# A change to a kernel

A Trainium2 kernel in Tile. Each change is traced through the code before it is run; then its result is given, and at the end why.

## The inputs

From the reference program:

~~~python
D_MODEL = 2048
BATCH = 1
SEQ = 256
DEPTH = 1
DEC_BATCH = 8
DEC_SEQ = 4
PAST_LEN = 2048
PAGE_SIZE = 128
CONV_DIM = D_MODEL // 2
CONV_GROUPS = 8
CONV_WIDTH = 3
SG_DIM = D_MODEL // 2
SG_GROUPS = 8
SG_HEAD = SG_DIM // SG_GROUPS
CHUNK = 128
D_FF = -(-8 * D_MODEL // (3 * 256)) * 256
N_MOD = 6
EPS = 1e-6
IN_SPLITS = (CONV_DIM, CONV_DIM, CONV_DIM, SG_DIM, SG_DIM, D_MODEL, D_MODEL)
IN_COLS = sum(IN_SPLITS)
kernel_name = "hybrid_shortconv_gmlp_decoder_step"
_drawn_inputs = setup_inputs
def setup_inputs(seed: int = 0) -> dict:
    key = jax.random.key(seed)
    ks = jax.random.split(key, 24)
    nrm = lambda k, shape, scale: jax.random.normal(k, shape, jnp.float32) * scale
    L = DEPTH
    return {
        "x_prompt": nrm(ks[0], (BATCH, SEQ, D_MODEL), 1.0),
        "x_sample": nrm(ks[1], (DEC_BATCH, DEC_SEQ, D_MODEL), 1.0),
        "state_conv": nrm(ks[2], (L, DEC_BATCH, CONV_WIDTH - 1, CONV_DIM), 1.0),
        "c_prompt": nrm(ks[3], (BATCH, D_MODEL), 1.0),
        "c_sample": nrm(ks[4], (DEC_BATCH, D_MODEL), 1.0),
        "g_mix": 1.0 + nrm(ks[5], (L, D_MODEL), 0.02),
        "g_ffn": 1.0 + nrm(ks[6], (L, D_MODEL), 0.02),
        "w_ada": nrm(ks[7], (L, D_MODEL, N_MOD * D_MODEL), 0.5 * D_MODEL ** -0.5),
        "b_ada": nrm(ks[8], (L, N_MOD * D_MODEL), 0.02),
        "w_in": nrm(ks[9], (L, D_MODEL, IN_COLS), D_MODEL ** -0.5),
        "w_conv": nrm(ks[10], (L, CONV_WIDTH, CONV_DIM), CONV_WIDTH ** -0.5),
        "g_v": 1.0 + nrm(ks[11], (L, SG_DIM), 0.02),
        "w_sg": nrm(ks[12], (L, SG_GROUPS, CHUNK, CHUNK), CHUNK ** -0.5),
        "b_sg": 1.0 + nrm(ks[13], (L, SG_GROUPS, CHUNK), 0.02),
        "w_pa": nrm(ks[14], (L, CONV_DIM, D_MODEL), CONV_DIM ** -0.5),
        "w_pb": nrm(ks[15], (L, SG_DIM, D_MODEL), SG_DIM ** -0.5),
        "w_out": nrm(ks[16], (L, D_MODEL, D_MODEL), D_MODEL ** -0.5),
        "w_ffn_in": nrm(ks[17], (L, D_MODEL, 2 * D_FF), D_MODEL ** -0.5),
        "w_ffn_out": nrm(ks[18], (L, D_FF, D_MODEL), D_FF ** -0.5),
        "g_final": 1.0 + nrm(ks[19], (D_MODEL,), 0.02),
    }
def setup_inputs(seed=0):
    import zlib
    import numpy as np
    out = dict(_drawn_inputs(seed))
    spreads = {}
    factors = {'g_ffn': 8.0, 'g_v': 7.889, 'b_sg': 24.519, 'g_final': 8.369}
    for name, (base, spread) in spreads.items():
        noise = np.random.default_rng([zlib.crc32(name.encode()), seed]).standard_normal(out[name].shape)
        drawn = base * np.exp(spread * noise) if base else spread * noise
        out[name] = __import__('jax').numpy.asarray(drawn.astype(out[name].dtype))
    for name, factor in factors.items():
        out[name] = (out[name] * factor).astype(out[name].dtype)
    return out
~~~

## The kernel

This version passes the check below.

~~~python
import numpy as np
import concourse.bass as bass
from concourse import mybir
F32 = mybir.dt.float32
F32R = mybir.dt.float32r
BF16 = mybir.dt.bfloat16
ALU = mybir.AluOpType
AF = mybir.ActivationFunctionType
P = 128
D = 2048
T = 288
TP = 256
TU = T + 10
NB = 8
NS = 4
NC = 9
DFF = 5632
SLOTS = 92
RAW = 7
SEG = 4
SPB = 4
GK = 0.7978845608028654
GC = 0.044715
EPS = 1e-6
C_BADA, C_GMIX, C_SEL, C_SELK, C_ID, C1_END = np.cumsum([0, 96, 16, 36, 18, 128]).tolist()
C_GFFN, C_GFIN, C_WCONV, C_STATE, C_MASK, C_MASKS, C2_END = np.cumsum([0, 16, 16, 24, 128, 128, 32]).tolist()
ADA_UNITS = [
    ("aA", (16, 16, 0, 0), 2, 4),
    ("aC", (18, 18, 2, 2), 3, 2),
    ("aD", (21, 21, 5, 5), 3, 2),
    ("aE", (24, 28, 8, 12), 4, 1),
    ("a2", (32, 36, 40, 44), 4, 1),
    ("a3", (48, 52, 56, 60), 4, 1),
    ("a4", (64, 68, 72, 76), 4, 1),
    ("a5", (80, 84, 88, 92), 4, 1),
]
TB = (0, 128, 160)
ROOTLESS = 32
LATER = 48
XCUT = (0, 2, 6, 10, 14, 16)
STREAMS = {
    "wA": (0, 2, 8),
    "wB": (2, 3, 4),
    "wX": (5, 3, 4),
    "wC": (2, 6, 2),
    "wD": (8, 8, 2),
    "pa": (0, 8, 2),
    "pb": (0, 8, 2),
    "wo": (0, 16, 1),
    "fk": (0, 4, 4),
    "fi": (0, 16, 1),
    "f0": (0, 11, 1),
    "f1": (11, 11, 1),
    "f2": (22, 11, 1),
    "f3": (33, 11, 1),
}
def decoder_kernel(tc, d):
    nc = tc.nc
    from contextlib import ExitStack
    with ExitStack() as es:
        def pool(name, bufs=1, **kw):
            return es.enter_context(tc.tile_pool(name=name, bufs=bufs, **kw))
        pc = pool("const")
        pw = pool("wstream")
        pslot = pool("slots", SLOTS)
        ptmp = pool("tmp", 5)
        pps = pool("psum", 4, space=bass.MemoryType.PSUM)
        with tc.manual_schedule(engines={nc.tensor.engine}):
            _body(tc, nc, d, pc, pw, pslot, ptmp, pps)
def _body(tc, nc, d, pc, pw, pslot, ptmp, pps):
    ids = [0]
    def nm(s):
        ids[0] += 1
        return f"{s}_{ids[0]}"
    def const(name, shape, dt=F32):
        return pc.tile(shape, dt, tag=name, name=name)
    def slot(dt=F32, shape=(P, T)):
        return pslot.tile(list(shape), dt, tag="s", name=nm("s"), padded_shape=[P, TU])
    def tmp(n=T):
        return ptmp.tile([P, n], F32, tag="t", name=nm("t"), padded_shape=[P, TU])
    def psmain():
        return pps.tile([P, 512], F32, tag="main", name=nm("pm"), bufs=4)
    def psmisc():
        return pps.tile([P, 512], F32, tag="misc", name=nm("px"), bufs=3)
    V, A, G, PE, SY = nc.vector, nc.scalar, nc.gpsimd, nc.tensor, nc.sync
    ct = const("ct", [P, 16, NC])
    A.dma_start(ct, d["c"])
    cp1 = const("cp1", [P, C1_END])
    A.dma_start(cp1, d["cpack1"])
    cp = const("cp", [P, C2_END])
    bada = cp1[:, C_BADA : C_BADA + 96]
    gmix = cp1[:, C_GMIX : C_GMIX + 16]
    gffn = cp[:, C_GFFN : C_GFFN + 16]
    gfin = cp[:, C_GFIN : C_GFIN + 16]
    wconv = cp[:, C_WCONV : C_WCONV + 24].rearrange("p (m k) -> p m k", k=3)
    state = cp[:, C_STATE : C_STATE + 128].rearrange("p (m b k) -> p m b k", m=8, k=2)
    ident = cp1[:, C_ID : C_ID + 128]
    mask = cp[:, C_MASK : C_MASK + 128]
    masks = cp[:, C_MASKS : C_MASKS + 32]
    sel = cp1[:, C_SEL : C_SEL + 36]
    selk = cp1[:, C_SELK : C_SELK + 18]
    x = const("x", [P, 16, T])
    def load_x(i):
        a, b = XCUT[i : i + 2]
        SY.dma_start(x[:, a:b, :], d["x"][:, a:b, :])
    ones = const("ones", [P, P])
    V.memset(ones, 1.0)
    mhalf = const("mhalf", [P, 16])
    V.memset(mhalf, -0.5)
    cs = const("cs", [P, 16, 32])
    V.memset(cs, 0.0)
    ctt = const("ctt", [P, 16, NC])
    A.activation(ctt, ct, AF.Tanh, scale=0.5)
    V.scalar_tensor_tensor(ctt, ctt, 1.0, ct, ALU.add, ALU.mult)
    V.tensor_scalar(cs[:, :, :NC], ctt, 0.5, None, ALU.mult)
    mod = const("mod", [P, 96, NC])
    gm1 = const("gm1", [P, 16, NC])
    gm2 = const("gm2", [P, 16, NC])
    zout = const("zout", [P, 8, 18])
    class SquareSum:
        def __init__(self):
            self.acc, self.last = None, None
        def add(self, a):
            q = tmp() if self.last is not None else ptmp.tile([P, T], F32, tag="acc", name=nm("acc"), bufs=1)
            A.activation(q, a, AF.Square)
            if self.last is not None:
                if self.acc is None:
                    self.acc = self.last
                else:
                    V.tensor_tensor(self.acc, self.acc, self.last, ALU.add)
            self.last = q
    def token_rstd(ss, n, half=False, gaps=None):
        got = {}
        steps = [lambda: sums(got, ss, 0), lambda: sums(got, ss, 3), lambda: roots(got, n, half)]
        for f, gap in zip(steps, gaps or (0, 0, 0)):
            if gaps:
                later(f, gap)
            else:
                f()
        return got
    def sums(got, ss, c):
        if c == 0:
            got["ps"] = psmisc()
        square_sum(got["ps"], ss.last if c else ss.acc, c, True, True)
    def square_sum(ps, a, c, first, last):
        for tb, o in enumerate(TB):
            PE.matmul(
                ps[:, c + tb : c + tb + 1],
                a[:, o : o + 128],
                ones[:, 0:1],
                start=first,
                stop=last,
                skip_group_check=True,
            )
    def roots(got, n, half, both=True):
        ps = got["ps"]
        r = got["r"] = ptmp.tile([P, 3], F32, tag="r", name=nm("r"), bufs=2)
        e = ptmp.tile([P, 3], F32, tag="e", name=nm("e"), bufs=2)
        V.tensor_scalar(e, ps[:, 0:3], 1.0 / n, EPS, ALU.mult, ALU.add)
        if both:
            V.scalar_tensor_tensor(e, ps[:, 3:6], 1.0 / n, e, ALU.mult, ALU.add)
        G.tensor_tensor(r, e, mhalf[:, 0:3], ALU.pow)
        if half:
            V.tensor_scalar(r, r, 0.5, None, ALU.mult)
    def rstd_bcast(got):
        r = got["r"]
        ps = psmisc()
        for tb in range(3):
            a = 0 if tb < 2 else 96
            PE.matmul(
                ps[:, TB[tb] + a : TB[tb] + 128],
                r[a:, tb : tb + 1].to_broadcast([P - a, P]),
                ident[a:, a:],
                start=True,
                stop=True,
            )
        return ps[:, :T]
    def triple(out, w, a, first, last):
        (wh, wl), (ah, al) = w, a
        PE.matmul(out, wh, ah, start=first, stop=False)
        PE.matmul(out, wh, al, start=False, stop=False)
        lh = PE.matmul(out, wl, ah, start=False, stop=last)
        since[0] += 1
        return lh
    pending, since = [], [0]
    def later(f, gap=0):
        if not pending:
            since[0] = 0
        pending.append((f, gap))
    def drain(force=False):
        while pending and (force or since[0] >= pending[0][1]):
            since[0] = 0
            pending.pop(0)[0]()
    def sam(ap):
        return ap.rearrange("p (b s) -> p b s", s=NS)
    def bc4(ap):
        return ap.unsqueeze(2).to_broadcast([P, NB, NS])
    def split(a, n=T):
        hi = slot(F32R, (P, n))
        A.copy(hi, a)
        lo = slot(F32R, (P, n))
        V.tensor_tensor(lo, a, hi.bitcast(F32), ALU.subtract)
        return hi, lo
    def normed(kt, rb):
        t = slot()
        V.tensor_tensor(t, x[:, kt, :], rb, ALU.mult)
        return t
    def modulate(ks, get, gm, sh0, out):
        hs, his = {}, {}
        def affine(k, t):
            h = tmp()
            hi = slot(F32R)
            A.activation(
                h[:, :TP], t[:, :TP], AF.Identity, bias=mod[:, sh0 + k, 0:1], scale=gm[:, k, 0:1]
            )
            V.tensor_tensor(sam(h[:, TP:]), sam(t[:, TP:]), bc4(gm[:, k, 1:]), ALU.mult)
            V.tensor_tensor(sam(h[:, TP:]), sam(h[:, TP:]), bc4(mod[:, sh0 + k, 1:]), ALU.add)
            A.copy(hi, h)
            hs[k], his[k] = h, hi
        def finish_(k):
            lo = slot(F32R)
            V.tensor_tensor(lo, hs[k], his[k].bitcast(F32), ALU.subtract)
            out[k] = (his[k], lo)
        ts = {}
        n = len(ks)
        for i in range(n + 2):
            if i < n:
                ts[i] = get(ks[i])
            if 1 <= i <= n:
                affine(ks[i - 1], ts.pop(i - 1))
            if i >= 2:
                finish_(ks[i - 2])
    def residual(m, ps, gt0):
        t = tmp()
        V.tensor_tensor(sam(t[:, TP:]), sam(ps[:, TP:T]), bc4(mod[:, gt0 + m, 1:]), ALU.mult)
        V.scalar_tensor_tensor(x[:, m, :TP], ps[:, :TP], mod[:, gt0 + m, 0:1], x[:, m, :TP], ALU.mult, ALU.add)
        V.tensor_tensor(x[:, m, TP:], t[:, TP:], x[:, m, TP:], ALU.add)
    def gelu2(a):
        q = tmp()
        A.activation(q, a, AF.Square)
        V.tensor_scalar(q, q, GC, 1.0, ALU.mult, ALU.add)
        V.tensor_tensor(q, q, a, ALU.mult)
        A.activation(q, q, AF.Tanh, scale=GK)
        V.scalar_tensor_tensor(a, q, 1.0, a, ALU.add, ALU.mult)
    class Step:
        defer = False
        raw = None
        parts = None
    class Ada(Step):
        cur = {}
        def __init__(self, unit, blk):
            self.name, self.fb, self.nq, self.nk = unit
            self.blk = blk
        def load(self):
            self.ks = 2 if self.fb[0] == self.fb[1] else 1
            n = self.nk * 512 * self.nq // self.ks
            self.raw = pw.tile([P, n], F32, tag="raw", name=nm("raw"), bufs=RAW, padded_shape=[P, 2048])
            w = 1024 if self.name == "aA" else n
            for o in range(0, n, w):
                SY.dma_start(self.raw[:, o : o + w], d[self.name][self.blk][:, o : o + w])
        def split(self):
            pass
        half = None
        def run(self):
            w, ks = self.nq * 128, self.ks
            if self.blk == 0:
                Ada.cur[self.name] = pps.tile([P, 512], F32, tag="ada", name=nm("ada"), bufs=1)
            acc = Ada.cur[self.name]
            for k in range(self.nk // ks):
                if self.half and 2 * k * ks == self.nk:
                    self.half()
                for j in range(4):
                    kt = self.blk * self.nk + k * ks + j % ks
                    o = (k * 4 + j) * w
                    PE.matmul(
                        acc[32 * j : 32 * j + 32, :w],
                        cs[:, kt, :],
                        self.raw[:, o : o + w],
                        start=(kt < ks),
                        stop=(kt >= 16 - ks),
                        tile_position=(0, 32 * j),
                        skip_group_check=True,
                    )
            if (self.blk + 1) * self.nk == 16 and not self.defer:
                self.tail()
        def tail(self, gap=3):
            w, ks, acc = self.nq * 128, self.ks, Ada.cur[self.name]
            ev = ptmp.tile([P, 512], F32, tag="ev", name=nm("ev"), bufs=1)
            A.copy(ev[:, :w], acc[:, :w])
            def rest():
                ps = psmisc()
                sl, ng = (sel, 4) if ks == 1 else (selk, 2)
                c = ng * NC
                for q in range(self.nq):
                    PE.matmul(ps[:, c * q : c * q + c], ev[:, 128 * q : 128 * q + 128], sl, start=True, stop=True)
                pv = ps[:, : c * self.nq].rearrange("p (q j i) -> p q j i", j=ng, i=NC)
                for j in range(ng):
                    f, nq = self.fb[j * ks], self.nq
                    V.tensor_tensor(
                        mod[:, f : f + nq, :],
                        pv[:, :, j, :],
                        bada[:, f : f + nq].unsqueeze(2).to_broadcast([P, nq, NC]),
                        ALU.add,
                    )
            if gap:
                later(rest, gap)
            else:
                rest()
    class Blk(Step):
        def __init__(self, name, idx, rhs, sink):
            self.name, self.idx, self.rhs, self.sink = name, idx, rhs, sink
            self.k0, self.nk, self.nm = STREAMS[name]
        def load(self):
            n = self.nk * self.nm * 128
            self.raw = pw.tile([P, n], F32, tag="raw", name=nm("raw"), bufs=RAW, padded_shape=[P, 2048])
            for a in range(0, n, self.cut or n):
                e = min(n, a + (self.cut or n))
                SY.dma_start(self.raw[:, a:e], d[self.name][self.idx][:, a:e])
        cut, width, outer = None, T, False
        def split(self, most=99):
            n = self.nk * self.nm
            nseg = -(-n // SEG)
            per = -(-n // nseg)
            self.parts = self.parts or []
            for s in range(len(self.parts), n, per):
                if most == 0:
                    return
                most -= 1
                e = min(n, s + per)
                w = (e - s) * 128
                hi = pw.tile([P, w], F32R, tag="hi", name=nm("hi"), bufs=SPB, padded_shape=[P, SEG * 128])
                A.copy(hi, self.raw[:, s * 128 : e * 128])
                lo = pw.tile([P, w], F32R, tag="lo", name=nm("lo"), bufs=SPB, padded_shape=[P, SEG * 128])
                V.tensor_tensor(lo, self.raw[:, s * 128 : e * 128], hi.bitcast(F32), ALU.subtract)
                for i in range(e - s):
                    self.parts.append((hi[:, i * 128 : i * 128 + 128], lo[:, i * 128 : i * 128 + 128]))
        def run(self):
            if self.outer:
                return self.run_outer()
            for j in range(self.nm):
                ps = psmain()
                for k in range(self.nk):
                    triple(
                        ps[:, : self.width], self.parts[j * self.nk + k], self.rhs(self.k0 + k), k == 0, k == self.nk - 1
                    )
                    if k < self.nk - 1:
                        drain()
                self.sink(self.idx * self.nm + j, ps)
                drain()
        def run_outer(self):
            pss = [psmain() for _ in range(self.nm)]
            h = self.nk // 2
            for k0 in (0, h):
                for j, ps in enumerate(pss):
                    for k in range(k0, k0 + h):
                        triple(ps[:, :T], self.parts[j * self.nk + k], self.rhs(self.k0 + k), k == 0, k == self.nk - 1)
            for j, ps in enumerate(pss):
                self.sink(self.idx * self.nm + j, ps)
            drain()
    class KBlk(Blk):
        def run(self):
            if self.idx == 0:
                S["kps"] = [psmain() if j else psmisc() for j in range(self.nm)]
            nb = 16 // self.nk
            for k in range(self.nk):
                ah, al = self.rhs(self.idx * self.nk + k)
                first, last = self.idx + k == 0, self.idx == nb - 1 and k == self.nk - 1
                for j in range(self.nm):
                    ps = S["kps"][j]
                    self.last = triple(ps[:, :TU], self.parts[k * self.nm + j], (ah, al), first, last)
                    if not last:
                        drain()
            if self.idx == nb - 1:
                drain(True)
                for j, ps in enumerate(S.pop("kps")):
                    self.sink(j, ps)
    class Do(Step):
        def __init__(self, f, gap=0):
            self.f, self.gap = f, gap
        def load(self):
            pass
        split = load
        def run(self):
            self.f()
    units = {u[0]: u for u in ADA_UNITS}
    def ada(name):
        u = units[name]
        return [Ada(u, b) for b in range(16 // u[3])]
    S = {}
    wb = const("wb", [P, 288], BF16)
    G.memset(wb, 1.0)
    idle = psmain()
    def warm(n):
        for _ in range(n):
            PE.matmul(idle[:, :T], wb[:, :P], wb, start=True, stop=True)
    def squares1():
        qs = []
        for i in range(4):
            q = pw.tile([P, 2048], F32, tag="raw", name=nm("q"), bufs=RAW)
            qs.append(q)
        def part_of(q, o, n):
            return q[:, o * T : (o + n) * T].rearrange("p (k t) -> p k t", t=T)
        q0, q4 = part_of(qs[3], 2, 2), part_of(qs[3], 0, 2)
        q1, q2, q3 = (part_of(q, 0, 4) for q in qs[:3])
        for i, q in enumerate((q0, q1, q2, q3, q4)):
            a, b = XCUT[i : i + 2]
            A.activation(q, x[:, a:b, :], AF.Square)
        V.tensor_tensor(q1[:, 0:2], q1[:, 0:2], q0, ALU.add)
        V.tensor_tensor(q1, q1, q2, ALU.add)
        V.tensor_tensor(q1, q1, q3, ALU.add)
        S["sq"] = [q1[:, i] for i in range(4)] + [q4[:, i] for i in range(2)]
    def sums1():
        got = S["r1"] = {"ps": psmisc()}
        qs = S.pop("sq")
        for i, q in enumerate(qs):
            for tb, o in enumerate(TB):
                PE.matmul(
                    got["ps"][:, tb : tb + 1],
                    q[:, o : o + 128],
                    ones[:, 0:1],
                    start=i + tb == 0,
                    stop=False,
                    skip_group_check=True,
                )
        roots(got, D, False, False)
    def norm1():
        ps = rstd_bcast(S["r1"])
        S["rb1"] = ptmp.tile([P, T], F32, tag="rb", name=nm("rb"), bufs=1)
        A.copy(S["rb1"], ps)
        mk_h1(0, 2, False).run()
    h1, xe = {}, {}
    def mk_xe():
        gm_of(0, 2)
        for k in range(2):
            a = tmp(TU)
            hi = slot(F32R, (P, TU))
            V.memset(a[:, T + NC :], 0.0)
            A.activation(a[:, :TP], x[:, k, :TP], AF.Copy, scale=gm1[:, k, 0:1])
            V.tensor_tensor(sam(a[:, TP:T]), sam(x[:, k, TP:]), bc4(gm1[:, k, 1:]), ALU.mult)
            V.tensor_copy(a[:, T : T + NC], mod[:, k, :])
            A.copy(hi, a)
            lo = slot(F32R, (P, TU))
            V.tensor_tensor(lo, a, hi.bitcast(F32), ALU.subtract)
            xe[k] = (hi, lo)
    def gm_of(k0, k1):
        V.scalar_tensor_tensor(
            gm1[:, k0:k1, :],
            mod[:, 16 + k0 : 16 + k1, :],
            1.0,
            gmix[:, k0:k1].unsqueeze(2).to_broadcast([P, k1 - k0, NC]),
            ALU.add,
            ALU.mult,
        )
    def mk_h1(k0, k1, gm=True):
        def f():
            if gm:
                gm_of(k0, k1)
            modulate(range(k0, k1), lambda k: normed(k, S["rb1"]), gm1, 0, h1)
        return Do(f)
    part, raws = {}, {}
    def sinkA(m, ps):
        t = slot(shape=(P, TU) if m < ROOTLESS else (P, T))
        part[m] = t[:, :T]
        w = T
        if m < ROOTLESS:
            raws[m], w = t, TU
        if m % 2:
            A.copy(t[:, :w], ps[:, :w])
        else:
            V.tensor_copy(t[:, :w], ps[:, :w])
    def rescale(m0, m1):
        def f():
            for m in range(m0, m1):
                t = raws.pop(m)
                G.tensor_tensor(t[:, :T], t[:, :T], S["rb1"], ALU.mult)
                A.activation(t[:, :TP], t[:, :TP], AF.Identity, bias=t[:, T : T + 1])
                V.tensor_tensor(sam(t[:, TP:T]), sam(t[:, TP:T]), bc4(t[:, T + 1 : T + NC]), ALU.add)
        return Do(f, None)
    def sinkB(m, ps):
        V.tensor_tensor(part[m], ps[:, :T], part[m], ALU.add)
    ya, yb, u2 = {}, {}, {}
    vn, wsg = {}, {}
    def sinkD(m, ps):
        a = part[m]
        V.tensor_tensor(a, ps[:, :T], a, ALU.add)
        if 32 <= m < 40:
            gelu2(a)
            if m == 32:
                S["accv"] = SquareSum()
            S["accv"].add(a)
        elif 24 <= m < 32:
            gelu2(a)
            u2[m - 24] = a
        elif m >= 40:
            A.activation(a, a, AF.Tanh, scale=0.5)
        elif m >= 16:
            mix_conv(m - 16)
    def mix_conv(j):
        b, c, hc = part.pop(j), part.pop(8 + j), part.pop(16 + j)
        z = tmp()
        V.tensor_tensor(z, c, hc, ALU.mult)
        V.tensor_copy(zout[:, j, 0:2], z[:, TP - 2 : TP])
        V.tensor_copy(zout[:, j, 2:].rearrange("p (b k) -> p b k", k=2), sam(z[:, TP:])[:, :, 2:])
        zs = ptmp.tile([P, NB, 6], F32, tag="zs", name=nm("zs"), bufs=2)
        V.tensor_copy(zs[:, :, 0:2], state[:, j])
        V.tensor_copy(zs[:, :, 2:], sam(z[:, TP:]))
        o = tmp()
        w = [wconv[:, j, k : k + 1] for k in range(3)]
        V.tensor_scalar(o[:, :TP], z[:, :TP], w[2], None, ALU.mult)
        V.scalar_tensor_tensor(o[:, 1:TP], z[:, : TP - 1], w[1], o[:, 1:TP], ALU.mult, ALU.add)
        V.scalar_tensor_tensor(o[:, 2:TP], z[:, : TP - 2], w[0], o[:, 2:TP], ALU.mult, ALU.add)
        os = sam(o[:, TP:])
        V.tensor_scalar(os, zs[:, :, 2:], w[2], None, ALU.mult)
        V.scalar_tensor_tensor(os, zs[:, :, 1:5], w[1], os, ALU.mult, ALU.add)
        V.scalar_tensor_tensor(os, zs[:, :, 0:4], w[0], os, ALU.mult, ALU.add)
        V.tensor_tensor(o, o, b, ALU.mult)
        ya[j] = split(o)
        if j == 7:
            SY.dma_start(d["o_z"], zout)
    def v_stats():
        S["rv"] = token_rstd(S["accv"], 4096, True, (1, 1, 0))
        S["gv"] = []
        for i in range(4):
            t = slot(shape=(P, 256))
            SY.dma_start(t, d["gv"][:, 256 * i : 256 * i + 256])
            S["gv"].append(t)
    def v_transpose():
        def one(i, tb):
            def f():
                rv = S["rv"]["r"]
                o = 96 if tb == 2 else 0
                ps = psmisc()
                for q in range(2):
                    a = part[32 + 2 * i + q]
                    PE.transpose(ps[:, 128 * q : 128 * q + 128], a[:, TB[tb] : TB[tb] + 128], ident)
                t = slot(shape=(P, 256))
                V.scalar_tensor_tensor(
                    t[o:], ps[o:, :256], rv[o:, tb : tb + 1], S["gv"][i][o:], ALU.mult, ALU.mult
                )
                vn[tb, i] = t
                if tb == 1:
                    SY.dma_start(d["o_vp"][:, 256 * i : 256 * i + 256], t)
                if tb == 2:
                    SY.dma_start(d["o_vs"][:, 256 * i : 256 * i + 256], t[96:])
                    for q in range(2):
                        part.pop(32 + 2 * i + q)
            return f
        for i in range(4):
            for tb in range(3):
                later(one(i, tb), 2)
    def sg_load():
        for i in range(4):
            t = slot(shape=(P, 256))
            SY.dma_start(t, d["wsg"][:, 256 * i : 256 * i + 256])
            tv = t.rearrange("p (g t) -> p g t", g=2)
            G.tensor_tensor(tv, tv, mask.unsqueeze(1).to_broadcast([P, 2, P]), ALU.mult)
            b = slot(shape=(P, 256))
            SY.dma_start(b, d["bsg"][:, 256 * i : 256 * i + 256])
            wsg[i] = (tv, b.rearrange("p (g t) -> p g t", g=2))
        t = slot(shape=(P, 256))[96:]
        SY.dma_start(t, d["wsgs"])
        tv = t.rearrange("p (g t) -> p g t", g=8)
        G.tensor_tensor(tv, tv, masks[96:].unsqueeze(1).to_broadcast([32, 8, 32]), ALU.mult)
        wsg["s"] = tv
    def spatial(g):
        def f():
            i, q = g // 2, g % 2
            sl = slice(128 * q, 128 * q + 128)
            w, b = wsg[i]
            ps = psmisc()
            PE.matmul(ps[:, 0:128], vn[0, i][:, sl], w[:, q, :], start=True, stop=True)
            PE.matmul(ps[:, 128:256], vn[1, i][:, sl], w[:, q, :], start=True, stop=True)
            PE.matmul(ps[:, 256:288], vn[2, i][96:, sl], wsg["s"][:, g, :], start=True, stop=True)
            t = tmp()
            V.tensor_tensor(
                t[:, :TP].rearrange("p (n t) -> p n t", n=2),
                ps[:, :TP].rearrange("p (n t) -> p n t", n=2),
                b[:, q, :].unsqueeze(1).to_broadcast([P, 2, P]),
                ALU.add,
            )
            V.tensor_tensor(
                sam(t[:, TP:]), sam(ps[:, TP:T]), b[:, q, :NS].unsqueeze(1).to_broadcast([P, NB, NS]), ALU.add
            )
            V.scalar_tensor_tensor(t, t, 0.5, u2[g], ALU.mult, ALU.mult)
            yb[g] = split(t)
            part.pop(24 + g)
            if q:
                wsg.pop(i)
                for tb in range(3):
                    vn.pop((tb, i))
        return Do(f)
    m1, mg = {}, {}
    def sink_pa(m, ps):
        a = part.pop(40 + m)
        V.scalar_tensor_tensor(a, a, 1.0, ps[:, :T], ALU.add, ALU.mult)
        m1[m] = a
    def sink_pb(m, ps):
        b = part.pop(56 + m)
        V.scalar_tensor_tensor(b, b, 1.0, ps[:, :T], ALU.add, ALU.mult)
        a = m1.pop(m)
        V.tensor_tensor(a, a, b, ALU.add)
        mg[m] = split(a)
    def half_gt():
        V.tensor_scalar(mod[:, 32:48, :], mod[:, 32:48, :], 0.5, None, ALU.mult)
    def sink_wo(m, ps):
        residual(m, ps, 32)
        if m == 0:
            S["acc2"] = SquareSum()
        S["acc2"].add(x[:, m, :])
        if m == 8:
            V.scalar_tensor_tensor(
                gm2, mod[:, 64:80, :], 1.0, gffn.unsqueeze(2).to_broadcast([P, 16, NC]), ALU.add, ALU.mult
            )
        for k in range(2 * m - 16, 2 * m - 14) if m >= 8 else ():
            a = tmp(TU)
            A.activation(a[:, :TP], x[:, k, :TP], AF.Copy, scale=gm2[:, k, 0:1])
            G.tensor_tensor(sam(a[:, TP:T]), sam(x[:, k, TP:]), bc4(gm2[:, k, 1:]), ALU.mult)
            G.tensor_copy(a[:, T : T + NC], mod[:, 48 + k, :])
            G.memset(a[:, T + NC :], 0.0)
            xg[k] = split(a, TU)
    h2, xg = {}, {}
    def rstd2():
        S["r2"] = token_rstd(S["acc2"], D, gaps=(6, 3, 0))
    def norm2():
        ps = rstd_bcast(S["r2"])
        S["rb2"] = ptmp.tile([P, T], F32, tag="rb", name=nm("rb"), bufs=1)
        A.copy(S["rb2"], ps)
    def mk_h2(k0, k1):
        def f():
            modulate(range(k0, k1), lambda k: normed(k, S["rb2"]), gm2, 48, h2)
        return Do(f)
    act = {}
    def sink_fi(i, ps):
        f, up = i // 2, i % 2
        if not up:
            S["gate"] = ps
            return
        pg = S.pop("gate")
        t = tmp()
        A.activation(t, pg[:, :T], AF.Tanh, scale=0.5)
        V.scalar_tensor_tensor(t, t, 1.0, pg[:, :T], ALU.add, ALU.mult)
        V.scalar_tensor_tensor(t, t, 0.5, ps[:, :T], ALU.mult, ALU.mult)
        act[f] = split(t)
    def sink_fk(i, ps):
        w = ptmp.tile([P, NC], F32, tag="w9", name=nm("w9"), bufs=2)
        A.copy(w, ps[:, T : T + NC])
        t = slot()
        V.tensor_tensor(t, ps[:, :T], S["rb2"], ALU.mult)
        V.tensor_scalar(t[:, :TP], t[:, :TP], w[:, 0:1], None, ALU.add)
        V.tensor_tensor(sam(t[:, TP:]), sam(t[:, TP:]), bc4(w[:, 1:]), ALU.add)
        sink_fi(i, t)
    def sink_fo(q):
        def f(m, ps):
            residual(m, ps, 80)
            if q == 3:
                if m == 0:
                    S["acc3"] = SquareSum()
                S["acc3"].add(x[:, m, :])
                A.activation(x[:, m, :], x[:, m, :], AF.Copy, scale=gfin[:, m : m + 1])
        return f
    def finish():
        rb = rstd_bcast(token_rstd(S["acc3"], D))
        cuts = (0, 1, 2, 4, 6, 8, 10, 12, 14, 16)
        for i, j in zip(cuts, cuts[1:]):
            v = x[:, i:j, :]
            V.tensor_tensor(v, v, rb.unsqueeze(1).to_broadcast([P, j - i, T]), ALU.mult)
            SY.dma_start(d["o_y"][:, i:j, :], v)
    rh1 = h1.__getitem__
    def at(main, plan):
        out, n = [], 0
        for s in main:
            out.append(s)
            if isinstance(s, Blk):
                n += 1
                out += plan.pop(n, [])
        assert not plan
        return out
    aA, aC, aD, aE = ada("aA"), ada("aC"), ada("aD"), ada("aE")
    aA[3].defer = True
    wA = [Blk("wA", i, (xe if i < ROOTLESS // 8 else h1).__getitem__, sinkA) for i in range(9)]
    wB = [Blk("wB", i, rh1, lambda m, ps: sinkB(LATER + m, ps)) for i in range((72 - LATER) // 4)]
    wX = [Blk("wX", i, rh1, lambda m, ps: sinkB(LATER + m, ps)) for i in range((72 - LATER) // 4)]
    wC = [Blk("wC", i, rh1, sinkB) for i in range(LATER // 2)]
    for b in wA[: ROOTLESS // 8]:
        b.width = TU
    wA[0].cut, wA[1].cut, wA[2].cut = 512, 1024, 1024
    steps = [Do(lambda: warm(36)), aA[0], Do(lambda: warm(10)), aA[1], Do(lambda: warm(14)), aA[2], Do(lambda: warm(16)), aA[3]]
    steps += [Do(lambda: warm(2)), Do(lambda: aA[3].tail(0)), Do(mk_xe), Do(lambda: warm(12))]
    def root():
        later(sums1, 8)
        later(norm1, 6)
    plan = {2: [Do(root, None)], 6: aC[:4], 8: aC[4:] + [mk_h1(2, 5)]}
    for i in range(4):
        plan[5 + i] = [rescale(8 * i, 8 * i + 8)] + plan.get(5 + i, [])
    steps += at(wA, plan)
    steps += at(wB, {2: aD[:4], 4: aD[4:] + [mk_h1(5, 8)]})
    steps += at(wX + wC, {3: aE[:4], 8: aE[4:8], 13: aE[8:12], 18: aE[12:] + [mk_h1(8, 12), mk_h1(12, 16)]})
    def wD(m0, m1):
        return [Blk("wD", i, rh1, sinkD) for i in range(m0 // 2, m1 // 2)]
    first = wD(32, 40)
    first[0].outer = True
    steps2 = first + wD(24, 26) + [Do(v_stats)] + wD(26, 32)
    for j in range(0, 8, 2):
        steps2 += wD(j, j + 2) + wD(8 + j, 10 + j) + wD(16 + j, 18 + j)
    steps2 += wD(40, 44) + [Do(v_transpose)] + wD(44, 72) + [Do(sg_load)]
    sp = {2 + i // 2 + i % 2 * 0: [] for i in range(8)}
    for g in range(8):
        sp[2 + g // 2].append(spatial(g))
    steps2 += at([Blk("pa", i, ya.__getitem__, sink_pa) for i in range(8)], sp)
    steps2 += [Blk("pb", i, yb.__getitem__, sink_pb) for i in range(8)]
    steps2 += [Blk("wo", i, mg.__getitem__, sink_wo) for i in range(16)]
    a2, a3, a4, a5 = ada("a2"), ada("a3"), ada("a4"), ada("a5")
    visits = [a2[:4], a2[4:8], a2[8:12], a2[12:] + [Do(half_gt)]]
    visits += [a3[:4], a3[4:8], a3[8:12], a3[12:], a4[:4], a4[4:8], a4[8:12], a4[12:]]
    steps += at(steps2, dict(zip((2, 7, 12, 17, 22, 26, 30, 34, 39, 44, 49, 54), visits)))
    steps.append(Do(rstd2))
    def ffin(q):
        fi = [Blk("fi", i - 4, h2.__getitem__, lambda j, ps: sink_fi(j + 4, ps)) for i in range(max(4, 22 * q), 22 * q + 22)]
        return fi
    def ffout(q):
        return [Blk(f"f{q}", i, act.__getitem__, sink_fo(q)) for i in range(16)]
    fk = [KBlk("fk", i, xg.__getitem__, sink_fk) for i in range(4)]
    nxt = ffin(1)
    steps += [fk[0], Do(norm2, 6), mk_h2(0, 6), fk[1], mk_h2(6, 11), fk[2], mk_h2(11, 16), fk[3]]
    steps += at(ffin(0) + nxt[:2], {2: a5[:4], 6: a5[4:8], 10: a5[8:12], 14: a5[12:]})
    for q in range(3):
        steps += ffout(q) + nxt[2:]
        nxt = ffin(q + 2) if q < 2 else []
        steps += nxt[:2]
    steps += ffout(3) + [Do(finish, None)]
    AHEAD = RAW
    n = len(steps)
    stream = [s for s in steps if not isinstance(s, Do)]
    pos = {id(s): i for i, s in enumerate(stream)}
    for s in stream[:4]:
        s.load()
    load_x(0)
    for s in stream[4:6]:
        s.load()
    load_x(1)
    load_x(2)
    stream[6].load()
    load_x(3)
    load_x(4)
    squares1()
    SY.dma_start(cp, d["cpack2"])
    blks = [s for s in stream if isinstance(s, Blk)]
    nxt, cur = 0, 0
    for s in steps:
        if isinstance(s, Do):
            if pending and s.gap is not None:
                later(s.run, s.gap)
            else:
                s.run()
            continue
        i = pos[id(s)]
        if i + AHEAD < len(stream):
            stream[i + AHEAD].load()
        while (
            nxt < len(blks)
            and blks[nxt].raw is not None
            and nxt <= cur + 1
            and not (blks[nxt].defer and blks[nxt] is not s)
        ):
            blks[nxt].split()
            nxt += 1
        s.run()
        if isinstance(s, Blk):
            cur += 1
def _pack(w, k0, nk, nmt):
    c = w.shape[1]
    b = w[k0 * P : (k0 + nk) * P].reshape(nk, P, c // (nmt * P), nmt, P)
    return np.ascontiguousarray(b.transpose(2, 1, 3, 0, 4)).reshape(c // (nmt * P), P, nmt * nk * P)
def _feat(v):
    return np.ascontiguousarray(v.reshape(-1, P).T)
def kernel(**inputs):
    import concourse.bacc as _bacc
    import concourse.tile as _tile
    from concourse.bass_utils import run_bass_kernel_spmd as _run
    a = {k: np.asarray(v) for k, v in inputs.items()}
    arr = {}
    xall = np.concatenate([a["x_prompt"][0], a["x_sample"].reshape(NB * NS, D)], 0)
    arr["x"] = np.ascontiguousarray(xall.reshape(T, 16, P).transpose(2, 1, 0))
    call = np.concatenate([a["c_prompt"], a["c_sample"]], 0)
    arr["c"] = np.ascontiguousarray(call.reshape(NC, 16, P).transpose(2, 1, 0))
    wsg = a["w_sg"][0]
    tt = np.arange(P)
    mask = (tt[:, None] <= tt[None, :]).astype(np.float32)
    r = np.arange(32)
    masks = np.zeros((P, 32), np.float32)
    masks[96:] = (r[:, None] // NS == r[None, :] // NS) & (r[:, None] <= r[None, :])
    sel = np.zeros((P, 36), np.float32)
    selk = np.zeros((P, 18), np.float32)
    for j in range(4):
        for i in range(NC):
            sel[32 * j + i, NC * j + i] = 1
            selk[32 * j + i, NC * (j // 2) + i] = 1
    arr["cpack1"] = np.ascontiguousarray(np.concatenate([_feat(a["b_ada"][0]), _feat(a["g_mix"][0]), sel, selk, np.eye(P, dtype=np.float32)], 1))
    arr["cpack2"] = np.ascontiguousarray(
        np.concatenate(
            [
                _feat(a["g_ffn"][0]),
                _feat(a["g_final"]),
                a["w_conv"][0].reshape(3, 8, P).transpose(2, 1, 0).reshape(P, 24),
                a["state_conv"][0].reshape(NB, 2, 8, P).transpose(3, 2, 0, 1).reshape(P, 128),
                mask,
                masks,
            ],
            1,
        )
    )
    arr["gv"] = np.ascontiguousarray(np.broadcast_to(a["g_v"][0][None], (P, 1024)))
    arr["bsg"] = np.ascontiguousarray(np.broadcast_to(a["b_sg"][0].reshape(1, 1024), (P, 1024)))
    arr["wsg"] = np.ascontiguousarray(wsg.transpose(2, 0, 1)).reshape(P, 1024)
    ws4 = wsg[:, :NS, :NS].transpose(2, 0, 1)
    arr["wsgs"] = np.ascontiguousarray(np.tile(ws4, (NB, 1, NB))).reshape(32, 256)
    wada = a["w_ada"][0]
    for name, fb, nq, nk in ADA_UNITS:
        w = nq * P
        cols = [wada[:, f * P : f * P + w].reshape(16, P, w) for f in fb]
        if fb[0] == fb[1]:
            s = np.stack([c[j % 2 :: 2] for j, c in enumerate(cols)], 2)
            nk //= 2
        else:
            s = np.stack(cols, 2)
        nb = s.shape[0] // nk
        s = s.reshape(nb, nk, P, 4 * w).transpose(0, 2, 1, 3)
        arr[name] = np.ascontiguousarray(s).reshape(nb, P, nk * 4 * w)
    src = {
        "wA": a["w_in"][0],
        "wB": a["w_in"][0][:, LATER * P :],
        "wX": a["w_in"][0][:, LATER * P :],
        "wC": a["w_in"][0][:, : LATER * P],
        "wD": a["w_in"][0],
        "pa": a["w_pa"][0],
        "pb": a["w_pb"][0],
        "wo": a["w_out"][0],
    }
    wfi = a["w_ffn_in"][0].reshape(D, 2, DFF // P, P)
    src["fi"] = np.ascontiguousarray(wfi.transpose(0, 2, 1, 3)).reshape(D, 2 * DFF)
    for q in range(4):
        src[f"f{q}"] = a["w_ffn_out"][0]
    fk = src["fi"][:, : 4 * P].reshape(4, 4, P, 4 * P).transpose(0, 2, 1, 3)
    arr["fk"] = np.ascontiguousarray(fk).reshape(4, P, 16 * P)
    src["fi"] = src["fi"][:, 4 * P :]
    for name, (k0, nk, nmt) in STREAMS.items():
        if name != "fk":
            arr[name] = _pack(src[name], k0, nk, nmt)
    outs = {"o_y": (P, 16, T), "o_z": (P, 8, 18), "o_vp": (P, 1024), "o_vs": (32, 1024)}
    nc = _bacc.Bacc("TRN2", target_bir_lowering=False, num_devices=1, dynamic_dma_scratch_size=1024)
    d = {}
    for k, v in arr.items():
        d[k] = nc.dram_tensor(f"in_{k}", v.shape, mybir.dt.from_np(v.dtype), kind="ExternalInput").ap()
    for k, s in outs.items():
        d[k] = nc.dram_tensor(k, s, F32, kind="ExternalOutput").ap()
    with _tile.TileContext(nc) as tc:
        decoder_kernel(tc, d)
    res = _run(nc, [{f"in_{k}": v for k, v in arr.items()}], core_ids=[0]).results[0]
    y = res["o_y"].reshape(P, 16, T).transpose(2, 1, 0).reshape(T, D)
    z = res["o_z"].reshape(P, 8, 18).transpose(2, 1, 0).reshape(18, 1024)
    return (
        np.ascontiguousarray(y[:TP]).reshape(1, TP, D),
        np.ascontiguousarray(y[TP:]).reshape(NB, NS, D),
        np.ascontiguousarray(z[:2]).reshape(1, 1, 2, 1024),
        np.ascontiguousarray(z[2:]).reshape(1, NB, 2, 1024),
        np.ascontiguousarray(res["o_vp"]).reshape(1, 1, P, 8, P),
        np.ascontiguousarray(res["o_vs"]).reshape(1, NB, NS, 8, P),
    )
~~~

## The check

Each version is built for the chip and then run in the instruction-level simulator with its race detector on. The run must end, and the outputs must be finite and agree with the reference within bounds. A version can fail by a data race, a semaphore race, a deadlock, NaN or inf, wrong values, a read of memory that it has not written, or a refusal by the build. The simulator fills memory that was never written with NaN and refuses most reads of bytes that still belong to an earlier tile. Tile gives a tile its slot at its first write; tiles of one tag take their slots in the order in which the code first writes them, while other ready work may be reordered; a deadlock over slots is found when the kernel is built.

## Change 1, to the kernel above

~~~diff
--- before.py
+++ after.py
@@ -1,3 +1,4 @@
+import contextlib
 import numpy as np
 import concourse.bass as bass
 from concourse import mybir
@@ -283,10 +284,13 @@
                     )
             if (self.blk + 1) * self.nk == 16 and not self.defer:
                 self.tail()
-        def tail(self, gap=3):
+        def tail(self, gap=3, scaled=None, copied=None):
             w, ks, acc = self.nq * 128, self.ks, Ada.cur[self.name]
             ev = ptmp.tile([P, 512], F32, tag="ev", name=nm("ev"), bufs=1)
             A.copy(ev[:, :w], acc[:, :w])
+            if copied:
+                warm(2)
+                copied()
             def rest():
                 ps = psmisc()
                 sl, ng = (sel, 4) if ks == 1 else (selk, 2)
@@ -302,6 +306,8 @@
                         bada[:, f : f + nq].unsqueeze(2).to_broadcast([P, nq, NC]),
                         ALU.add,
                     )
+                    if scaled and j == 0:
+                        scaled()
             if gap:
                 later(rest, gap)
             else:
@@ -310,13 +316,13 @@
         def __init__(self, name, idx, rhs, sink):
             self.name, self.idx, self.rhs, self.sink = name, idx, rhs, sink
             self.k0, self.nk, self.nm = STREAMS[name]
-        def load(self):
+        def load(self, a0=0, a1=None):
             n = self.nk * self.nm * 128
-            self.raw = pw.tile([P, n], F32, tag="raw", name=nm("raw"), bufs=RAW, padded_shape=[P, 2048])
-            for a in range(0, n, self.cut or n):
+            self.raw = self.raw or pw.tile([P, n], F32, tag="raw", name=nm("raw"), bufs=RAW, padded_shape=[P, 2048])
+            for a in range(a0, a1 or n, self.cut or n):
                 e = min(n, a + (self.cut or n))
                 SY.dma_start(self.raw[:, a:e], d[self.name][self.idx][:, a:e])
-        cut, width, outer = None, T, False
+        cut, width, outer, pace = None, T, False, None
         def split(self, most=99):
             n = self.nk * self.nm
             nseg = -(-n // SEG)
@@ -346,6 +352,8 @@
                     if k < self.nk - 1:
                         drain()
                 self.sink(self.idx * self.nm + j, ps)
+                if self.pace:
+                    self.pace(j)
                 drain()
         def run_outer(self):
             pss = [psmain() for _ in range(self.nm)]
@@ -394,21 +402,26 @@
         for _ in range(n):
             PE.matmul(idle[:, :T], wb[:, :P], wb, start=True, stop=True)
     def squares1():
-        qs = []
-        for i in range(4):
-            q = pw.tile([P, 2048], F32, tag="raw", name=nm("q"), bufs=RAW)
-            qs.append(q)
+        qa, qb = (pw.tile([P, 2048], F32, tag="raw", name=nm("q"), bufs=RAW) for _ in range(2))
+        for q in (qa, qb):
+            G.memset(q[:, 7 * T : 7 * T + 1], 0.0)
         def part_of(q, o, n):
             return q[:, o * T : (o + n) * T].rearrange("p (k t) -> p k t", t=T)
-        q0, q4 = part_of(qs[3], 2, 2), part_of(qs[3], 0, 2)
-        q1, q2, q3 = (part_of(q, 0, 4) for q in qs[:3])
-        for i, q in enumerate((q0, q1, q2, q3, q4)):
-            a, b = XCUT[i : i + 2]
-            A.activation(q, x[:, a:b, :], AF.Square)
-        V.tensor_tensor(q1[:, 0:2], q1[:, 0:2], q0, ALU.add)
-        V.tensor_tensor(q1, q1, q2, ALU.add)
-        V.tensor_tensor(q1, q1, q3, ALU.add)
+        q1, q0, q2, q4 = part_of(qa, 0, 4), part_of(qa, 4, 2), part_of(qb, 0, 4), part_of(qb, 4, 2)
+        def square(q, i):
+            return lambda: A.activation(q, x[:, XCUT[i] : XCUT[i + 1], :], AF.Square)
+        def add(o, q):
+            return lambda: V.tensor_tensor(o, o, q, ALU.add)
         S["sq"] = [q1[:, i] for i in range(4)] + [q4[:, i] for i in range(2)]
+        return {
+            (0, 5): square(q0, 0),
+            (1, 1): square(q1, 1),
+            (1, 3): add(q1[:, 0:2], q0),
+            (1, 4): square(q2, 2),
+            (1, 6): add(q1, q2),
+            (2, 1): square(q2, 3),
+            (2, 3): lambda: (square(q4, 4)(), add(q1, q2)()),
+        }
     def sums1():
         got = S["r1"] = {"ps": psmisc()}
         qs = S.pop("sq")
@@ -430,18 +443,33 @@
         mk_h1(0, 2, False).run()
     h1, xe = {}, {}
     def mk_xe():
-        gm_of(0, 2)
-        for k in range(2):
-            a = tmp(TU)
+        end = tmp(2 * (TU - TP)).rearrange("p (k t) -> p k t", k=2)
+        V.memset(end[:, :, T + NC - TP :], 0.0)
+        def scaled(k):
             hi = slot(F32R, (P, TU))
-            V.memset(a[:, T + NC :], 0.0)
-            A.activation(a[:, :TP], x[:, k, :TP], AF.Copy, scale=gm1[:, k, 0:1])
-            V.tensor_tensor(sam(a[:, TP:T]), sam(x[:, k, TP:]), bc4(gm1[:, k, 1:]), ALU.mult)
-            V.tensor_copy(a[:, T : T + NC], mod[:, k, :])
-            A.copy(hi, a)
+            A.activation(hi[:, :TP], x[:, k, :TP], AF.Copy, scale=gm1[:, k, 0:1])
             lo = slot(F32R, (P, TU))
-            V.tensor_tensor(lo, a, hi.bitcast(F32), ALU.subtract)
             xe[k] = (hi, lo)
+        def ends(k):
+            V.tensor_tensor(sam(end[:, k, : T - TP]), sam(x[:, k, TP:]), bc4(gm1[:, k, 1:]), ALU.mult)
+            V.tensor_copy(end[:, k, T - TP : T - TP + NC], mod[:, k, :])
+            V.tensor_copy(xe[k][0][:, TP:], end[:, k, :])
+        def rest(k):
+            hi, lo = xe[k]
+            V.scalar_tensor_tensor(
+                lo[:, :TP], x[:, k, :TP], gm1[:, k, 0:1], hi[:, :TP].bitcast(F32), ALU.mult, ALU.subtract
+            )
+            V.tensor_tensor(lo[:, TP:], end[:, k, :], hi[:, TP:].bitcast(F32), ALU.subtract)
+        def weights(n):
+            wA[0].split(n)
+        aA[3].tail(0, lambda: gm_of(0, 2), lambda: weights(1))
+        for f in (scaled, ends):
+            f(0)
+        rest(0)
+        scaled(1)
+        ends(1)
+        rest(1)
+        weights(1)
     def gm_of(k0, k1):
         V.scalar_tensor_tensor(
             gm1[:, k0:k1, :],
@@ -683,11 +711,20 @@
     wC = [Blk("wC", i, rh1, sinkB) for i in range(LATER // 2)]
     for b in wA[: ROOTLESS // 8]:
         b.width = TU
-    wA[0].cut, wA[1].cut, wA[2].cut = 512, 1024, 1024
+    wA[0].cut, wA[1].cut, wA[2].cut, wA[3].cut = 512, 1024, 1024, 1024
+    def paced(i):
+        def f(j):
+            if j % 2 == 0:
+                wA[i if j < 4 else i + 1].split(1)
+            if (i, j) in S["paced"]:
+                S["paced"].pop((i, j))()
+        return f
+    for i in range(4):
+        wA[i].pace = paced(i)
     steps = [Do(lambda: warm(36)), aA[0], Do(lambda: warm(10)), aA[1], Do(lambda: warm(14)), aA[2], Do(lambda: warm(16)), aA[3]]
-    steps += [Do(lambda: warm(2)), Do(lambda: aA[3].tail(0)), Do(mk_xe), Do(lambda: warm(12))]
+    steps += [Do(mk_xe), Do(lambda: warm(10))]
     def root():
-        later(sums1, 8)
+        later(sums1, 10)
         later(norm1, 6)
     plan = {2: [Do(root, None)], 6: aC[:4], 8: aC[4:] + [mk_h1(2, 5)]}
     for i in range(4):
@@ -732,21 +769,26 @@
     n = len(steps)
     stream = [s for s in steps if not isinstance(s, Do)]
     pos = {id(s): i for i, s in enumerate(stream)}
+    head = contextlib.ExitStack()
+    head.enter_context(tc.manual_schedule(engines={A.engine, V.engine, SY.engine}))
     for s in stream[:4]:
         s.load()
+    stream[4].load(0, 512)
     load_x(0)
-    for s in stream[4:6]:
-        s.load()
+    stream[4].load(512)
+    S["paced"] = squares1()
+    stream[5].load()
     load_x(1)
     load_x(2)
     stream[6].load()
     load_x(3)
     load_x(4)
-    squares1()
     SY.dma_start(cp, d["cpack2"])
     blks = [s for s in stream if isinstance(s, Blk)]
     nxt, cur = 0, 0
     for s in steps:
+        if s is wA[3]:
+            head.close()
         if isinstance(s, Do):
             if pending and s.gap is not None:
                 later(s.run, s.gap)
@@ -760,9 +802,10 @@
             nxt < len(blks)
             and blks[nxt].raw is not None
             and nxt <= cur + 1
-            and not (blks[nxt].defer and blks[nxt] is not s)
+            and not (blks[nxt].pace and blks[nxt] is not s)
         ):
-            blks[nxt].split()
+            if not blks[nxt].pace:
+                blks[nxt].split()
             nxt += 1
         s.run()
         if isinstance(s, Blk):
~~~

### Trace

1. The hunks, in order.
- An import of `contextlib`.
- `Ada.tail` gains the hooks `scaled` and `copied`; it touches `mod`, `ev` and one misc PSUM tile.
- `Blk.load` takes a range and keeps an existing `self.raw` (tag raw, 7 bufs).
- `Blk` gains `pace`, called after each sink in `run`.
- `squares1` uses two raw tiles instead of four and returns a dict of closures keyed (block, j).
- `mk_xe` writes `hi` directly and keeps its tail columns in `end` (tag t). It also calls `tail` and splits two segments of `wA[0]` (tags hi and lo, `SPB` = 4 bufs each).
- `wA[0..3]` get `pace`, which calls `split(1)` at even j. `sums1` moves from gap 8 to gap 10.
- The loads are reordered under a manual schedule of A, V and SY, closed at `wA[3]`.
- The split loop skips blocks that have `pace`.

2. Partial loads. `stream[4].load(0, 512)` runs `range(0, 512, 512)` and copies columns 0:512. `load(512)` runs `range(512, 2048, 512)` and copies 512:2048. Both name the same raw tile, so all 2048 columns have a writer.

3. Squares coverage. `qa` holds q1 at columns 0:1152 and q0 at 1152:1728; `qb` holds q2 and q4 likewise. The memset at column 2016 is inside 2048 and gives each tile its first write. Is any x tile lost? q0 takes 0:2 and q1 takes 2:6. At (1,3) q0 is added to q1. q2 takes 6:10 at (1,4) and is added at (1,6). At (2,1) it is rewritten with 10:14, and is added at (2,3), where q4 takes 14:16. All sixteen are counted once.

4. Does `sums1` come after (2,3)? `root` runs after `wA[1]` and resets `since` to 0. `wA[2]` issues two triples per j, so `since` reaches 10 at the end of j = 4. The drain behind `self.pace(4)` fires `sums1`. The closures at j = 3 are already traced, so the matmuls read finished squares.

5. Raw slots. The first writes go aA0..aA3, wA0, qa, qb, wA1, wA2, wA3, wA4, wA5. wA1 to wA4 reuse the slots of aA0 to aA3, which the PE frees without needing the later loads. wA5 waits for the last read of wA0's raw, the fourth split segment at j = 2 of wA0. That read needs only data loaded before it on SY. The next tile, aC0, waits for `sums1` to leave qa, and x is fully loaded ahead of it in the SY order. No cycle appears here.

6. `mk_xe`. `aA[3].tail(0, ...)` has j = 0 with f = 16, so mod[16:18] is written before `gm_of(0, 2)` reads it. mod[0:2] comes at j = 1, before `ends` copies it. `end` is 84 wide viewed as 2 × 42: columns 0:32 are samples, 32:41 mod, 41 the memset zero. `hi[:, :TP]` and `hi[:, TP:]` are both written before `rest` reads them. The operands are SBUF tiles on VectorE or ScalarE, which the Trainium skill's SBUF page lets read and write there. This part is sound.

7. Segment counts. A wA block has nk = 2 and nm = 8, so n = 16, nseg = 4 and per = 4. Each segment serves two values of j: s0 for 0 and 1, s1 for 2 and 3, s2 for 4 and 5, s3 for 6 and 7. With `most=1`, a second pass meets `most == 0` and returns, so exactly one segment is made.

8. First trip, wA0. s0 and s1 come from `mk_xe`. Pace j = 0 makes s2 and j = 2 makes s3. Pace j = 4 makes wA1.s0, the fifth hi tile, which reuses the slot of wA0.s0, free after j = 1. Pace j = 6 makes wA1.s1 in the slot freed after j = 3. The PE's next need, s2 at j = 4, already exists. wA1 and wA2 repeat this, ending with wA3.s0 and wA3.s1 made in wA2's run. The pattern holds for these blocks.

9. Does the main loop agree with that pattern at the last paced block? Counting: at step wA0, nxt = 0 is `s`, so no split and nxt = 1; wA1 blocks further progress, and cur becomes 1. After wA1, nxt = 2 and cur = 2; after wA2, nxt = 3 and cur = 3. At step wA3, `blks[3] is s`, so nxt = 4. The loop then tests `blks[4]`, which is wA4. Its raw was set by `stream[8].load()` at aA1. `nxt <= cur + 1` is 4 <= 4. Its `pace` is None, because only `for i in range(4)` sets it. So `blks[4].split()` runs with most = 99, before `s.run()` of wA3.

10. Order of hi first writes around there: wA3.s0, wA3.s1, wA4.s0, wA4.s1, wA4.s2, wA4.s3. Then, inside wA3's run, pace j = 0 writes wA3.s2 and j = 2 writes wA3.s3. The later `wA[4].split(1)` calls find 16 parts and do nothing.

11. Slots with four bufs: wA3.s0, wA3.s1, wA4.s0 and wA4.s1 fill all four. wA4.s2 takes wA3.s0's slot after j = 1, and wA4.s3 takes wA3.s1's after j = 3. Now all four belong to wA4. wA3.s2 needs one of them freed. Each is read by wA4's matmuls, which follow wA3's on the tensor queue, itself under `manual_schedule`. wA3 at j = 4 reads wA3.s2. The wait closes on itself; tag lo closes in the same way.

12. Could other ready work break it? First writes of one tag keep code order, so wA3.s2 cannot pass wA4.s3. Even with a free PE order, wA4's `psmain` tiles are first written after wA3's j = 4..7 tiles of tag main, and those need s2. `head.close()` before wA3 frees only A, V and SY ordering and adds no slot.

13. Weighing: squares, `mk_xe` and the raw loads hold up. The slot cycle on hi and lo at wA3 is certain on every schedule and is met while slots are assigned at build time, ahead of any numeric outcome. The forecast is a deadlock: wA3's third segment waits for wA4, which waits for wA3.

Verdict before the run: it deadlocks (chance of passing: 4 in 100).

### Result

The version deadlocked.

~~~text
DeadlockException: Deadlock detected!
Tile zs_922_4832 (needed by I-4833, InstTensorCopy from kernel.py::533) is waiting for a slot of tag 'zs' of pool 'tmp' (bufs=2); all of that tag's slots are held by zs_875_4560, zs_881_4605.
Tile hi_126_649 (needed by I-650, InstTensorCopy from kernel.py::338) is waiting for a slot of tag 'hi' of pool 'wstream' (bufs=4); all of that tag's slots are held by hi_116_624, hi_118_628, hi_120_632, hi_122_636.
Tile raw_144_720 (needed by I-721, InstDMACopy from kernel.py::324) is waiting for a slot of tag 'raw' of pool 'wstream' (bufs=7); all of that tag's slots are held by raw_115_622, raw_11_166, raw_14_212, raw_15_238, raw_27_294, raw_52_385, raw_77_479.
If the tiles on a line above must be live at the same time, raise bufs= for their tag or give some of them another tag.
  line 899, in kernel: with _tile.TileContext(nc) as tc:
~~~

## Trying a fix

Steps 9 to 11 found this fault. `hi_126_649` is `wA3.s2`; its four holders, `hi_116_624` to `hi_122_636`, are the segments of `wA4`. The guard must hold `blks[4]` back while `wA3` runs, leaving pace to feed it and the `wA4` step to finish it.

~~~diff
--- before.py
+++ after.py
@@ -803,5 +803,5 @@
             and blks[nxt].raw is not None
             and nxt <= cur + 1
-            and not (blks[nxt].pace and blks[nxt] is not s)
+            and not (blks[nxt] is not s and (blks[nxt].pace or s in wA[:4]))
         ):
             if not blks[nxt].pace:
~~~

At `wA3` the loop now stops at nxt = 4. Pace writes wA3.s2, wA3.s3, wA4.s0 and wA4.s1 in the order of use; the `wA4` step resumes at 8 parts, makes two segments and then splits `wA5`, as in the passing kernel. The raw tile of `wA4` lives longer, but its release needs only matmuls of `wA3`. The remaining risk is a second fault behind the deadlock, in the later slots or the numbers, and it looks small. Chance of passing: 88 in 100.

The patched version passed the check.

The pass confirms that holding `blks[4]` back for the step of `wA3` removes the deadlock, in the simulator, as the patched version was not run on a chip. It does not test the other hunks one by one. The patch cures the fault and adds no wait or barrier; it gives up only the split of `wA4` as a whole during that step. Another place is the loop's split branch, which could finish `wA[3]` before it splits `wA4`.

## Why change 1 failed

The deciding rule is that tiles of one tag are first written in code order, so a segment that the current block still needs must not stand behind so many later segments that its slot can come free only after its own use. Waiting for an earlier read of the same block does no harm: `wA4.s2` waits only for j = 1 of `wA3`. It comes from Tile's slot assignment, here with `SPB = 4`. Before the change, `blks[nxt].split()` made each block whole and in block order, so all segments of a block existed before any of the next.

On a chip. The build stops while the instructions are being ordered, so no program exists and nothing reaches a chip.

The trace in hindsight. The forecast was right. Steps 9 to 11 decided it: step 9 finds the unpaced `blks[4]`, step 10 gives the order of first writes, and step 11 counts four slots against it. One remark in step 5 does not hold: aC0 need not wait for `sums1` to leave qa, because any free slot of the tag serves, and wA1's raw is last read by the split at j = 2 of wA1, before `sums1` at j = 4 of wA2. This does not touch the forecast. The finding that lo closes in the same way as hi is likely; the message prints only hi. The raw loads of step 5, the squares of step 3 and `mk_xe` of step 6 are unchanged in the patched version, whose pass supports them in the simulator.

To carry over. When some blocks split their weights piecemeal and others whole through one tag, write out the order of first writes at the boundary between the two kinds and check that each segment can get a slot without waiting for a read that comes after its own use; a later block's segment may come first if enough slots remain for that.
